# A change to a kernel

A Trainium2 kernel in Tile. Each change is traced through the code before it is run; then its result is given, and at the end why.

## The inputs

From the reference program:

~~~python
D_MODEL = 1024
BATCH = 1
SEQ = 512
DEPTH = 2
N_BRANCHES = 4
BRANCH_WIDTH = D_MODEL // N_BRANCHES
DIFF_HEADS = 4
DIFF_V_DIM = BRANCH_WIDTH // DIFF_HEADS
DIFF_QK_DIM = DIFF_V_DIM // 2
Q_BLOCK = 128
POOL_WINDOWS = (2, 4, 8, 16)
POOL_GROUP_WIDTH = BRANCH_WIDTH // 4
SCONV_WIDTH = 3
DELTA_HEADS = 4
DELTA_DK = BRANCH_WIDTH // DELTA_HEADS
DELTA_DV = BRANCH_WIDTH // DELTA_HEADS
DELTA_CONV_WIDTH = 5
DELTA_CHUNK = 64
D_FF = 2816
N_EXPERTS = 8
TOP_K = 2
D_FF_EXPERT = 2816
MOE_BLOCK = 128
N_ADA = 6
EPS = 1e-6
IN_SPLITS = (
    DIFF_HEADS * DIFF_QK_DIM, DIFF_HEADS * DIFF_QK_DIM,
    DIFF_HEADS * DIFF_QK_DIM, DIFF_HEADS * DIFF_QK_DIM,
    DIFF_HEADS * DIFF_V_DIM,
    BRANCH_WIDTH,
    BRANCH_WIDTH, BRANCH_WIDTH, BRANCH_WIDTH,
    DELTA_HEADS * DELTA_DK, DELTA_HEADS * DELTA_DK,
    DELTA_HEADS * DELTA_DV, DELTA_HEADS * DELTA_DV,
    2 * DELTA_HEADS, 2 * DELTA_HEADS,
)
IN_COLS = sum(IN_SPLITS)
F32 = jnp.float32
~~~

The reference program's inputs, by name, type and shape:

~~~text
x: float32 [1, 512, 1024]
c: float32 [1, 1024]
ada_w: float32 [2, 1024, 6144]
ada_b: float32 [2, 6144]
norm_mix_pre: float32 [2, 1024]
norm_mix_post: float32 [2, 1024]
norm_ffn_pre: float32 [2, 1024]
norm_ffn_post: float32 [2, 1024]
w_in: float32 [2, 1024, 2832]
diff_lambda: float32 [2, 4, 32]
diff_subln: float32 [2, 64]
pool_w: float32 [2, 4, 64, 64]
pool_scale: float32 [2, 256]
sconv_w: float32 [2, 3, 256]
delta_conv_w: float32 [2, 5, 768]
delta_a_log: float32 [2, 2, 4]
delta_dt_bias: float32 [2, 2, 4]
delta_norm: float32 [2, 64]
w_branch: float32 [2, 4, 256, 1024]
w_merge: float32 [2, 4, 1024, 1024]
b_merge: float32 [2, 4, 1024]
w_o: float32 [2, 1024, 1024]
ffn_w_gate: float32 [1, 1024, 2816]
ffn_w_up: float32 [1, 1024, 2816]
ffn_w_down: float32 [1, 2816, 1024]
router_w: float32 [1, 1024, 8]
router_b: float32 [1, 8]
moe_w_gate: float32 [1, 8, 1024, 2816]
moe_w_up: float32 [1, 8, 1024, 2816]
moe_w_down: float32 [1, 8, 2816, 1024]
~~~

## The kernel

This version passes the check below. Parts that the changes do not touch are left out, as marked.

~~~python
import math
from contextlib import ExitStack
import numpy as np
import concourse.bass as bass
import concourse.tile as tile
from concourse import mybir
FT = mybir.dt.float32
FR = mybir.dt.float32r
I32 = mybir.dt.int32
AF = mybir.ActivationFunctionType
OP = mybir.AluOpType
AX = mybir.AxisListType
PS = bass.MemoryType.PSUM
P = 128
T = 512
D = 1024
KT = D // P
NL = 2
F = 2816
NF = F // P
NE = 8
EPS = 1e-6
SLOPES = [2.0 ** (-2.0 * (h + 1)) for h in range(4)]
LINIT = [0.8 - 0.6 * math.exp(-0.3 * l) for l in range(NL)]
QSCALE = 32 ** -0.5
CAPS = [208, 192, 192, 192, 160, 128, 64, 64]
MOST = [2 * T // max(2, r + 1) for r in range(NE)]
# ... lines 28 to 34 stand in the diff
             ("cb", 1024), ("dz", 2560), ("q", 0), ("k", 256), ("va", 512)]
NWIN = len(WIN_ORDER)
WQ = 8
HS = [slice(0, T // 2), slice(T // 2, T)]
V_OFF = {}
_n = 0
for _name, _w in [("c", KT), ("ada_b", NL * 6 * KT), ("mix_pre", NL * KT), ("mix_post", NL * KT),
                  ("ffn_pre", NL * KT), ("ffn_post", NL * KT), ("b_merge", NL * 4 * KT), ("pool_scale", NL * 2),
                  ("sconv_w", NL * 2 * 3), ("dconv_w", NL * 6 * 5), ("subln", NL), ("dnorm", NL),
                  ("a_log", NL * 8), ("dt_bias", NL * 8), ("lam", NL * 128), ("router_b", NE)]:
    V_OFF[_name] = _n
    _n += _w
NV = _n
WB = 1280
HB = T // 2
FILL_G = 2
FILL_S = 3
FILL_A = 1
MRAW = 8
# ... lines 54 to 60 stand in the diff
FILL_T = 2
PARTS = ((0, 6), (6, 11))
KEEP = 3
FILL_B = 6
FILL_R = 2
FILL_F = 4
WAIT0 = (2, 3, 2, 3)
WAIT1 = (2, 3, 2, 3)
WAIT3 = (2, 3, 2, 3)
WAIT2 = (4, 5, 4, 5)
SUM_AT = 0
CST = [("ident", 128), ("ones", 128), ("tri", 128), ("neg", 128), ("edge", 32), ("bd2", 2), ("tok", 4), ("em8", 8),
       ("e8", 8)]
MCST = [("b1", 8), ("cap8", 8), ("wr", NW), ("wb", NW), ("e16", NW), ("lt16", NW * NW)]
NCST, NMCST = (sum(w for _, w in c) for c in (CST, MCST))
C_AT = {n: (c is MCST, sum(w for _, w in c[:i]), w) for c in (CST, MCST) for i, (n, w) in enumerate(c)}
def shape_constants():
# ... lines 78 to 83 left out
    put("ident", np.eye(P))
# ... lines 85 to 91 left out
    for half in range(2):
        for t in range(2):
            w = (2, 4, 8, 16)[2 * t + half]
            tt = np.concatenate([np.arange(8), np.arange(T - 8, T)])
            lo = np.clip(tt - w // 2, 0, T)
            hi = np.clip(tt + w // 2, 0, T)
            edge[64 * half:64 * half + 64, t] = w / (hi - lo)
# ... lines 99 to 103 left out
    put("b1", np.tile(np.array(BASE)[None] + 1, (P, 1)))
    put("cap8", np.tile(np.array(CAPS)[None], (P, 1)))
    pad = NW - len(WINDOWS)
    put("wr", np.tile(np.array([w[0] for w in WINDOWS] + [NE] * pad)[None], (P, 1)))
# ... lines 108 to 121 left out
def lay(inp):
# ... lines 123 to 175 left out
    gu = np.stack([g, u], 5)
# ... lines 177 to 180 left out
class Enc:
    def __init__(self, ctx, tc, a, out):
# ... lines 183 to 187 left out
        self.ps = self.es_ps.enter_context(tc.tile_pool(name="psum", bufs=1, space=PS))
        self.small = pool("small", 4)
        self.vec = self.cp.tile([P, NV], FT, name="vec")
        nc.sync.dma_start(self.vec, a["vec"])
        self.xp = pool("xp", 1)
        self.x = None
        self.cst = self.cp.tile([P, NCST], FT, name="cst")
        self.ident = self.C("ident")
# ... lines 196 to 201 left out
        self.pinned, self.last = False, {}
# ... lines 203 to 216 left out
    def chunk(self, src, width, keep=None):
# ... lines 218 to 238 left out
    def split(self, src, hname, lname, pool, bufs=None, shape=None):
# ... lines 240 to 243 left out
        self.nc.vector.tensor_tensor(l, src, h, op=OP.subtract)
# ... lines 245 to 248 left out
    def mm3(self, out, W, X, start, stop):
        t = self.nc.tensor
        t.matmul(out, W[0], X[0], start=start, stop=False)
        t.matmul(out, W[0], X[1], start=False, stop=False)
        self.last_mm = t.matmul(out, W[1], X[0], start=False, stop=stop).ins
# ... lines 254 to 270 left out
        self.acc = [self.bp.tile([P, T], FT, name="bt", bufs=2) for _ in range(2)]
        self.ht, self.sq = [self.bp.tile([P, T], FT, name="bo", bufs=2) for _ in range(2)]
# ... lines 273 to 281 left out
    def g_rstd(self, acc, scale, eps, wait=(2, 3)):
        nc = self.nc
        for _ in range(wait[0]):
# ... lines 285 to 293 left out
        for _ in range(wait[1]):
            yield
        R = self.pt()
# ... lines 297 to 302 left out
    def load_x(self, src, pool=None):
# ... lines 304 to 308 left out
    def g_pre(self, hv, acc, a, b, wait=(2, 3)):
        nc, s = self.nc, HS[hv]
        R = yield from self.g_rstd(acc, 1.0 / D, EPS, wait)
# ... lines 312 to 327 left out
    def g_post(self, hv, epsmul, to=None, nxt=None, wait=(2, 3, 2, 3)):
        nc, s = self.nc, HS[hv]
        R = yield from self.g_rstd(self.acc[0][:, s], 1.0 / D, EPS * epsmul, wait[:2])
# ... lines 331 to 340 left out
        if nxt:
            yield from self.g_pre(hv, acc, *nxt, wait[2:])
# ... lines 343 to 350 left out
    def g_proj(self, W, X=None):
        X = X or self.h
# ... lines 353 to 366 left out
    def proj(self, W, X=None):
        return self.drain(self.g_proj(W, X))
    def proj_half(self, W, hv):
        p = [self.mm(), self.mm()]
        for k in range(KT):
            X = [x[:, HS[hv]] for x in self.h[k]]
# ... lines 373 to 378 left out
        for _ in range(n):
# ... lines 380 to 385 left out
    def mark(self, ins):
        self.last[ins.ins.engine] = ins.ins
# ... lines 388 to 390 left out
    def set_fill(self, *gens, then=(), beside=(), every=3, after=0):
        assert self.filler is None
        side = (x for g in beside for x in g)
        self.ahead = True
        def run():
            for g in gens:
                yield from g
            self.ahead = False
            n = 0
            for g in then:
                for _ in g:
                    n += 1
                    if n % every == 0 and n >= after:
                        next(side, 0)
                    yield 1
            for _ in side:
                yield 1
        self.filler = run()
# ... lines 409 to 414 left out
    def g_bg(self, l):
# ... lines 416 to 457 left out
        pg = self.pt()
# ... lines 459 to 465 left out
        G, E, EK, EL = (sm(n) for n in ("G", "E", "EK", "EL"))
# ... lines 467 to 475 left out
    def g_conv(self, l, name, nz):
        nc = self.nc
        self.z[name] = z = []
        W = self.win(l, name)
# ... lines 480 to 567 left out
    def delta_mats(self, di):
# ... lines 569 to 599 left out
        R = dp.tile([P, 8, 2, 2, 64], FT, name="KQ").rearrange("p c a b t -> p (c a b) t")
# ... lines 601 to 637 left out
    def delta_group(self, g):
# ... lines 639 to 643 left out
        R, Mt = dl["R"], dl["Mt"]
# ... lines 645 to 654 left out
        nc.scalar.activation(Q, p, AF.Copy, scale=-1.0)
# ... lines 656 to 674 left out
        for si in range(2):
            s_ = 2 * g + si
            pair = slice(0, 4, 3) if si == 0 else slice(1, 3)
# ... lines 678 to 693 left out
            po = four()
# ... lines 695 to 724 left out
            sq = self.tmp.tile([P, 8, 64], FT, name="bt", bufs=2)
# ... lines 726 to 735 left out
        o = [self.tmp.tile([P, T], FT, name="bo", bufs=2) for _ in range(2)]
# ... lines 737 to 751 left out
    def g_dz(self, l):
        if l == 0:
            W = self.win(l, "dz")
            for m, p in enumerate((yield from self.g_proj(W))):
                self.dz_tile(m, slice(0, T), p, self.tmp.tile([P, T], FT, name="bt", bufs=2))
    def g_pool(self, l):
        nc = self.nc
        W = self.win(l, "pin")
# ... lines 760 to 796 left out
            o = self.tmp.tile([P, T], FT, name="bo", bufs=2)
# ... lines 798 to 800 left out
    def g_sconv(self, l):
        nc = self.nc
        pads = []
        W = self.win(l, "cc")
# ... lines 805 to 809 left out
        W = self.win(l, "cx")
# ... lines 811 to 821 left out
        W = self.win(l, "cb")
# ... lines 823 to 829 left out
    def start(self):
        nc, ap = self.nc, self.atp
        def sq(k):
            t = self.bp.tile([P, T], FT, name="bo", bufs=2)
# ... lines 834 to 836 left out
        a = self.bp.tile([P, T], FT, name="bt", bufs=2)
# ... lines 838 to 848 left out
        R = self.pt()
# ... lines 850 to 853 left out
        A = self.cp.tile([P, KT], FT, name="sc01")
        pq, pk = [[self.mm() for _ in range(2)] for _ in range(2)]
        pv = [self.pt() for _ in range(2)]
        for q in range(4):
# ... lines 858 to 883 left out
            for kk in range(2):
                k = 2 * q + kk
                t = self.bp.tile([P, T], FT, name="bo", bufs=2)
# ... lines 887 to 891 left out
                st, sp = k == 0, k == KT - 1
# ... lines 893 to 900 left out
    def attn_in(self, l):
# ... lines 902 to 938 left out
                t = self.bp.tile([P, T], FT, name="bo", bufs=2)
# ... lines 940 to 945 left out
        else:
            for name in ("q", "k", "dz"):
                qk(name, 0)
            W = self.win(l, "va")
# ... lines 950 to 970 left out
    def attention(self, l):
# ... lines 972 to 977 left out
        for pr in range(2):
            AT = []
            for hh in range(2):
# ... lines 981 to 983 left out
                at = ap.tile([P, 4, T], FT, name=f"AT{hh}", bufs=1)
                AT.append(at)
                hs = slice(32 * h, 32 * h + 32)
                for qb in range(4):
                    qs = slice(qb * P, qb * P + P)
                    ex, sm = [], self.small.tile([P, 2], FT, name="asum")
# ... lines 990 to 1020 left out
            sq = self.tmp.tile([P, T], FT, name="bt", bufs=2)
# ... lines 1022 to 1031 left out
            rb = self.tmp.tile([P, T], FT, name="bt", bufs=2).rearrange("p (a b c) -> p a b c", a=4, b=2)
# ... lines 1033 to 1036 left out
            oo = self.tmp.tile([P, T], FT, name="bo", bufs=2)
            nc.vector.scalar_tensor_tensor(oo, o, g, pR, op0=OP.mult, op1=OP.mult)
            self.oa.append(self.osplit(oo, 0, pr))
    def g_merge(self, l, i, o, first):
# ... lines 1041 to 1045 left out
        for j in range(4):
            W = self.chunk(self.a["w_gb"][(l * 4 + i) * 4 + j], 256)
            for mm, p in enumerate((yield from self.g_proj(W[:KT]))):
# ... lines 1049 to 1059 left out
                if first:
                    self.mg.append(self.xp.tile([P, T], FT, name=f"x{m}", bufs=1))
                    nc.vector.scalar_tensor_tensor(self.mg[m], th, 1.0, pb, op0=OP.add, op1=OP.mult)
                else:
                    t = self.tmp.tile([P, T], FT, name="bt", bufs=2)
                    nc.vector.scalar_tensor_tensor(t, th, 1.0, pb, op0=OP.add, op1=OP.mult)
                    nc.gpsimd.tensor_tensor(self.mg[m], self.mg[m], t, op=OP.add)
    def mixer(self, l, ada, late, to):
        nc, tc = self.nc, self.tc
        self.lay = l
        with ExitStack() as es:
            self.op = es.enter_context(tc.tile_pool(name=f"op{l}", bufs=1))
            self.tmp = self.bp
            with ExitStack() as es2:
# ... lines 1074 to 1085 left out
                self.set_fill(*[part[c] for c in FILL_ORD],
                              then=[self.g_merge(l, 0, self.oa, True), self.g_pool_out(l), self.g_oc(), self.g_merge(l, 1, self.ob, False),
                                    self.g_merge(l, 2, self.oc, False), self.g_merge(l, 3, None, False)],
                              beside=ad, every=ADA_E, after=ADA_AT)
                self.attention(l)
                self.end_gens()
            with ExitStack() as es2:
                self.dp = es2.enter_context(tc.tile_pool(name=f"dp{l}", bufs=1))
                with tc.tile_pool(name=f"dt{l}", bufs=1) as self.di:
                    self.delta_tm(l)
                with tc.tile_pool(name=f"dj{l}", bufs=1) as self.di:
                    self.delta_kq(l)
                self.dq = es2.enter_context(tc.tile_pool(name=f"dq{l}", bufs=1))
                with tc.tile_pool(name=f"dk{l}", bufs=1) as di:
                    self.delta_mats(di)
                with tc.tile_pool(name=f"dg{l}", bufs=1) as self.dg:
# ... lines 1102 to 1115 left out
            if l == NL - 1:
                with tc.tile_pool(name="hr", bufs=1) as hr:
# ... lines 1118 to 1131 left out
    def ffn(self, ada, to, nxt):
        nc = self.nc
        with self.tc.tile_pool(name="ff", bufs=1) as fp:
# ... lines 1135 to 1150 left out
            for hv in range(2):
                for j in range(2):
                    p = []
                    for n in "gu":
                        W = kept.get((n, j))
                        if W is None:
                            ks = keep.get((n, j))
                            W = self.chunk(self.a[f"ffn_{n}"][j], 256, self.parts(fp, ks) if ks else None)
# ... lines 1159 to 1167 left out
            for n, (j0, j1) in enumerate(PARTS):
                nf = 2 * (j1 - j0)
                act_tiles(nf, 4 if n == 0 else 0)
                for j in range(max(j0, 2), j1):
                    self.fill(FILL_F)
                    G = self.chunk(self.a["ffn_g"][j], 256)
# ... lines 1174 to 1176 left out
                if j1 < NF // 2:
                    for q in range(2):
                        ps = [self.pt() for _ in range(4)]
                        for j in range(j0, j1):
                            self.fill(2)
                            W = self.chunk(self.a["ffn_d"][j, :, q * D:q * D + D], 512)
# ... lines 1183 to 1205 left out
            spare = [([f"k{i}" for i in range(4)], 1), ([f"a{x}{f}" for f in (10, 11) for x in "HL"], 1),
                     (["sl", "sl", "sy", "sy"], 2)][:KEEP]
            for hv in range(2):
                for q in range(2):
                    ps = [self.pt() if hv == 0 else self.mm() for _ in range(2)]
                    for j in range(j0, j1):
                        W = kept.get((q, j))
                        if W is None:
# ... lines 1214 to 1217 left out
                            W = self.chunk(self.a["ffn_d"][j, :, q * D:q * D + D], 512, ks)
                            if ks:
                                kept[q, j] = W
                        for k in range(2):
                            f = 2 * (j - j0) + k
                            X = [x[:, HS[hv]] for x in act[f]]
# ... lines 1224 to 1230 left out
                        if q == 1 and j == j0 + SUM_AT:
                            self.drain(g_sum(hv, 0, first))
                    first = ps
# ... lines 1234 to 1238 left out
        for k4 in range(2):
# ... lines 1240 to 1245 left out
    def tm_rstd(self, src, eps, out=None, both=False):
# ... lines 1247 to 1250 left out
            t = self.bp.tile([P, T], FT, name="bo", bufs=2)
# ... lines 1252 to 1262 left out
    def tokens_out(self, hr, wo, gain, a, b):
        nc, t = self.nc, self.nc.tensor
        G, A, B = (self.st.tile([P, WB], FT, name="raw", bufs=3)[:, :D] for _ in range(3))
# ... lines 1266 to 1279 left out
        self.Ry, self.lo = self.cp.tile([P, 4], FT, name="Ry"), self.cp.tile([P, 4, 8], FT, name="lo")
        def turn(b):
            for k4 in range(2):
                q = self.pt()
                for kk in range(4):
                    t.transpose(q[:, kk * P:kk * P + P], self.x[4 * k4 + kk][:, b * P:b * P + P], self.ident)
                nc.scalar.activation(self.xT[2 * b + k4], q, AF.Copy)
        def parts():
            return [self.st.tile([P, WB], FR, name=f"w{x}", bufs=2)[:, :T] for x in "HL"]
# ... lines 1289 to 1318 left out
            y[b, i] = self.bp.tile([P, T], FT, name="bt", bufs=2)
# ... lines 1320 to 1340 left out
        def residual(b, p):
            R = self.tm_rstd(p, 4.0 * EPS, self.Ry[:, b:b + 1])
# ... lines 1343 to 1346 left out
        def logits(b):
            R, lo = self.Rt[:, b:b + 1], self.lo[:, b]
# ... lines 1349 to 1352 left out
        def norm(b):
            h = (hr if b % 2 else self.st).tile([P, D], FT, name="ada", bufs=1)
            R = self.Rt[:, b:b + 1]
# ... lines 1356 to 1366 left out
        for b in range(4):
            def step(i, k, p):
                if b == 0 and k % 2:
                    old_part(4 * i + k // 2)
                at = 8 * i + k
# ... lines 1372 to 1397 left out
    def route(self, mp, mk):
        nc = self.nc
        room = [mp.tile([P, T], FT, name=f"cc{i}", bufs=1) for i in range(2)]
# ... lines 1401 to 1408 left out
        tt = nc.vector.tensor_tensor
        red = nc.vector.tensor_reduce
        lo = self.lo
# ... lines 1412 to 1427 left out
        A = mk.tile([P, 4, 8], FR, name="rA")
        tt(A, oh[0], oh[1], op=OP.add)
# ... lines 1430 to 1434 left out
        nc.tensor.matmul(ppv, ltri, A, start=True, stop=False)
# ... lines 1436 to 1461 left out
        W, ps = t(4, 8), t(4)
        tt(W, lo, bc(mx[0]), op=OP.subtract)
        nc.scalar.activation(W, W, AF.Exp)
        red(ps, W, axis=AX.X, op=OP.add)
        nc.vector.reciprocal(ps, ps)
        tt(W, W, bc(ps), op=OP.mult)
        tt(W, W, A, op=OP.mult)
        red(ps, W, axis=AX.X, op=OP.add)
        nc.vector.reciprocal(ps, ps)
        tt(W, W, bc(ps), op=OP.mult)
# ... lines 1472 to 1475 left out
        return dict(key=keyR, pw=pwR, ids=ids, cr=cr, ints=ints)
    def windows(self, R, mk):
        nc = self.nc
        b0, b1 = (self.bp.tile([P, T], FT, name="bo", bufs=2) for _ in range(2))
        c = lambda x, n, m: x[:, n:n + m]
        s2 = lambda x, n, m: c(x, n, NW * m).rearrange("p (a b) -> p a b", a=NW)
        tt = nc.vector.tensor_tensor
        red = nc.vector.tensor_reduce
        act, wc, we, wn = (c(b0, i * NW, NW) for i in range(4))
        nw = c(b0, 4 * NW, 1)
        sel, q = s2(b0, 128, 8), s2(b0, 256, 8)
        tt(sel, self.C("wr").unsqueeze(2).to_broadcast([P, NW, 8]), self.C("e8")[:, None, :].to_broadcast([P, NW, 8]),
           op=OP.is_equal)
        for dst, src in ((wc, R["cr"]), (we, R["ids"])):
            tt(q, sel, src[:, None, :].to_broadcast([P, NW, 8]), op=OP.mult)
# ... lines 1491 to 1498 left out
        tt(sel, sel, row(act), op=OP.mult)
        tab = [mk.tile([P, NW], FT, name=f"ktab{i}") for i in range(3)]
        for dst, src in zip(tab, (self.C("wr"), we, self.C("wb"))):
            tt(q, sel, row(src), op=OP.mult)
# ... lines 1503 to 1507 left out
    def gu(self):
        return self.ps.tile([P, 2, T], FT, name="gu", bufs=2)
    def spare(self, k):
        return self.xp.tile([P, T], FT, name=f"x{k}", bufs=1)
    @staticmethod
    def blocks(cap):
        return [(0, cap, 1)] if cap <= P else [(0, P, 1), (P, cap - P, 2 if cap - P <= 64 else 1)]
    def slots(self, pool, keycol, cap):
        OH = pool.tile([P, 4, 256], FR, name="OH", bufs=1)
        for b in range(4):
            self.nc.vector.tensor_scalar(OH[:, b, :cap], self.iota[:, :cap], keycol(b), None, op0=OP.is_equal)
        return OH
    def slot_info(self, pool, OH, pwcol):
        nc = self.nc
        tp = pool.tile([P, 4, 2], FT, name="tp", bufs=1)
        nc.vector.tensor_copy(tp[:, :, 0], self.C("tok"))
        nc.vector.tensor_copy(tp[:, :, 1], pwcol)
        p = self.gu()[:, 0]
        for b in range(4):
            nc.tensor.matmul(p[:, 0:2], OH[:, b, :P].bitcast(FT), tp[:, b], start=b == 0, stop=b == 3)
        ip = pool.tile([P, 2], FT, name="ip", bufs=1)
        nc.vector.tensor_copy(ip, p[:, 0:2])
        return ip
# ... lines 1531 to 1537 stand in the diff
        for c, (s0, m, _) in enumerate(bl):
            for b in range(4):
                nc.tensor.matmul(p[:m, 2 * c:2 * c + 2], OH[:, b, s0:s0 + m], self.tokr[:, b], start=b == 0, stop=b == 3)
        for c, (s0, m, _) in enumerate(bl):
            nc.vector.tensor_copy(ix[:m, c:c + 1], p[:m, 2 * c:2 * c + 1])
            x = pool.tile([P, D], FT, name="xg", bufs=2)
            nc.gpsimd.indirect_dma_start(out=x[:m], out_offset=None, in_=self.hd,
                                         in_offset=bass.IndirectOffsetOnAxis(ap=ix[:m, c:c + 1], axis=0))
            rows.append(x)
        if first:
            nc.gpsimd.memset(ix, 0)
            self.hold = ix[0:1, 0:1]
        for _ in range(GATHER_WAIT):
# ... lines 1551 to 1557 stand in the diff
                    nc.tensor.transpose(p[:, kk * 256 + s0:kk * 256 + s0 + m], rows[c][:m, k * P:k * P + P],
                                        self.ident[:m, :m])
# ... lines 1560 to 1566 stand in the diff
            yield
    def wnext(self, pool):
        self.wfetch(pool)
        return self.wready.pop(0)
    def wfetch(self, pool, n=2):
        while len(self.wready) < n and self.wseq:
            src, i, plain = self.wseq.pop(0)
            self.wready.append(self.wchunk(pool, src()(i), plain))
    def wchunk(self, pool, src, plain):
        self.nw += 1
        if self.wide and not plain and self.nw % (WIDE + 1) == 0:
            n = self.nw // (WIDE + 1) % 2 * 4
            r = [self.bp.tile([P, T], FT, name=f"f{n + i}", bufs=1) for i in range(4)]
            for i in range(4):
                self.nc.sync.dma_start(r[i], src[:, i * T:i * T + T])
        else:
            t = pool.tile([P, 2048], FT, name="mraw", bufs=MRAW)
            if self.hold is not None:
                self.nc.gpsimd.tensor_copy(t[0:1, 0:1], self.hold)
                self.hold = None
            self.nc.sync.dma_start(t, src)
# ... lines 1588 to 1591 left out
        for i in range(2):
            h = pool.tile([P, D], FR, name="mH", bufs=4)
            l = pool.tile([P, D], FR, name="mL", bufs=4)
            n = len(r) // 2
            for k in range(n):
                s = slice(k * D // n, (k + 1) * D // n)
                x = r[n * i + k]
                self.mark(self.nc.scalar.activation(h[:, s], x, AF.Copy))
                self.mark(self.nc.vector.tensor_tensor(l[:, s], x, h[:, s], op=OP.subtract))
            out.append((h, l))
        return out
    def gate_up(self, pool, e, j):
        nc, t = self.nc, self.nc.tensor
        X, n = e["X"], e["cap"]
        a = pool.tile([P, 2, 512], FR, name="ma", bufs=2)
        if n > P:
            pp = [self.gu(), self.gu()]
            for kh in range(2):
                W = self.wnext(pool)
                if kh and "OH" in e and e["base"] == BASE[ORDER[7]]:
                    self.fill()
                for i in range(2):
                    for k4 in range(4):
                        k = 4 * kh + k4
                        for f in range(2):
                            s = slice(k4 % 2 * T + i * 256 + f * P, k4 % 2 * T + i * 256 + f * P + P)
                            w = [x[:, s] for x in W[k4 // 2]]
                            t.matmul(pp[i][:, f, :2 * n], w[0], X[k][:, :, :n], start=k == 0, stop=False)
                            self.mark(t.matmul(pp[i][:, f, :n], w[1], X[k][:, 0, :n], start=False, stop=k == KT - 1))
            v = []
            for i in range(2):
                lo = self.spare(4 + i).rearrange("p (f s) -> p f s", f=2)[:, :, :n]
                nc.scalar.activation(lo, pp[i][:, :, n:2 * n], AF.Copy)
                x = self.spare(6 + i).rearrange("p (f s) -> p f s", f=2)[:, :, :n]
                nc.vector.tensor_tensor(x, pp[i][:, :, :n], lo, op=OP.add)
                v.append(x)
            s = self.bp.tile([P, T], FT, name="bt", bufs=2).rearrange("p (f s) -> p f s", f=2)[:, :, :n]
            nc.scalar.activation(s, v[0], AF.Silu)
            nc.vector.tensor_tensor(v[1], s, v[1], op=OP.mult)
            nc.scalar.activation(a[:, :, :n], v[1], AF.Copy)
            for s0, m, cp in self.blocks(n):
                at = self.low_at(n, s0, m)
                nc.vector.tensor_tensor(a[:, :, at:at + m], v[1][:, :, s0:s0 + m], a[:, :, s0:s0 + m], op=OP.subtract)
            return a
        pg = self.gu()[:, 0]
        for kh in range(2):
            W = self.wnext(pool)
# ... lines 1639 to 1654 stand in the diff
        nc.vector.tensor_tensor(y, s, v[:, 256:512], op=OP.mult)
# ... lines 1656 to 1686 stand in the diff
                        t.matmul(o[:2 * m], x, w[0], start=st, stop=False)
                        t.matmul(o[:2 * m], x, w[1], start=False, stop=sp)
                    else:
                        at = self.low_at(e["cap"], s0, m)
                        self.mm3(o[:m], (a[:, f, s0:s0 + m], a[:, f, at:at + m]), w, st, sp)
    def store(self, pool, e):
# ... lines 1693 to 1699 stand in the diff
                    nc.vector.tensor_tensor(yh, o[:m], t[:m], op=OP.add)
                elif h == 0:
                    nc.scalar.activation(yh, o[:m], AF.Copy)
                else:
                    nc.vector.tensor_copy(yh, o[:m])
                nc.gpsimd.dma_start(self.yd[e["base"] + s0:e["base"] + s0 + m, h * T:h * T + T], yh)
    def g_places(self, R, mk, mp):
        nc = self.nc
        tt = nc.vector.tensor_tensor
        sc = self.bp.tile([P, T], FT, name="bo", bufs=2)
# ... lines 1710 to 1720 left out
        tt(ok, ok, sel, op=OP.mult)
        tt(v(code), v(sel), con("b1"), op=OP.mult)
        q = t()
        tt(q, ok, key, op=OP.mult)
        tt(code, code, q, op=OP.add)
        yield
        nc.vector.scalar_tensor_tensor(low, sel, 4096.0, code, op0=OP.mult, op1=OP.subtract)
        hi, lo = t(4), t(4)
        red = nc.vector.tensor_reduce
        red(hi, v(code), axis=AX.X, op=OP.max)
        red(lo, v(low), axis=AX.X, op=OP.max)
        nc.vector.tensor_scalar(lo, lo, -1.0, 4096.0, op0=OP.mult, op1=OP.add)
        tt(ok, ok, pw, op=OP.mult)
        self.row, self.wrow = [], []
        def keep(name, i, w):
            a, b = mk.tile([P, 4], I32, name="i" + name), mk.tile([P, 4], FT, name="w" + name)
            nc.vector.tensor_copy(a, i)
            nc.vector.tensor_copy(b, w)
            self.row.append(a)
            self.wrow.append(b)
        self.info = mk.tile([P, 4, 4], FT, name="info")
        ws = []
        for n, x in (("lo", lo), ("hi", hi)):
            w = t(4)
            ws.append(w)
# ... lines 1746 to 1752 left out
        for n, x in enumerate((lo, *ws)):
# ... lines 1754 to 1756 left out
        tt(d, lo, hi, op=OP.subtract)
        tt(d, d, mine, op=OP.mult)
        tt(hi, hi, d, op=OP.add)
        tt(d, ws[1], mine, op=OP.mult)
        tt(d, ws[1], d, op=OP.subtract)
# ... lines 1762 to 1766 left out
    def g_xt(self):
        for b in range(4):
            for h in range(2):
                self.nc.sync.dma_start(self.xt[b * P:b * P + P, h * T:h * T + T], self.xT[2 * b + h])
            yield
    def g_out(self, pool, e):
# ... lines 1773 to 1775 left out
        bl = self.blocks(e["cap"])
# ... lines 1777 to 1779 left out
        for c, (s0, m, _) in enumerate(bl):
            for b in range(4):
                nc.tensor.matmul(p[:m, 4 * c:4 * c + 4], e["OH"][:, b, s0:s0 + m].bitcast(FT), self.info[:, b],
                                 start=b == 0, stop=b == 3)
# ... lines 1784 to 1789 left out
            t = pool.tile([P, 2 * D], FT, name="mraw", bufs=MRAW)
# ... lines 1791 to 1800 left out
        for b in range(4):
# ... lines 1802 to 1804 left out
            R = self.tm_rstd([half(f, 0), half(f, 1)], EPS)
# ... lines 1806 to 1815 left out
        for c, (s0, m, _) in enumerate(bl):
# ... lines 1817 to 1822 left out
        for c, (s0, m, _) in enumerate(bl):
# ... lines 1824 to 1832 left out
        for c, (s0, m, _) in enumerate(bl):
# ... lines 1834 to 1837 left out
    def finish(self, e):
        nc = self.nc
        for c, (s0, m, cp) in enumerate(self.blocks(e["cap"])):
# ... lines 1841 to 1845 left out
                    t = self.bp.tile([P, T], FT, name="bt", bufs=2)[:m]
                    nc.scalar.activation(t, o[m:2 * m], AF.Copy)
                    nc.vector.scalar_tensor_tensor(y[h], t, w, y[h], op0=OP.mult, op1=OP.add)
            R = self.tm_rstd(y, EPS)
# ... lines 1850 to 1855 left out
    def sum_rows(self, pool):
        nc = self.nc
        for b in range(4):
            for i in range(2):
                g = pool.tile([P, D], FT, name="xg", bufs=2)
                self.rows_of(g, self.yd, self.row[i][:, b:b + 1])
# ... lines 1862 to 1867 left out
    def all_rows(self, pool):
        nc = self.nc
        for b in range(4):
# ... lines 1871 to 1873 left out
            R = self.tm_rstd(f, EPS)
# ... lines 1875 to 1879 left out
    def g_gain(self, mk):
        g = self.scale_col(1, 5, "ffn_post", False)
        self.G = mk.tile([P, D], FT, name="G")
        for k4 in range(2):
            p = self.gu()[:, 0]
            for kk in range(4):
                k = 4 * k4 + kk
                self.nc.tensor.matmul(p[:, kk * P:kk * P + P], g[:, k:k + 1].to_broadcast([P, P]), self.ident, start=True,
                                      stop=True)
            self.nc.scalar.activation(self.G[:, k4 * T:k4 * T + T], p, AF.Copy)
            yield
    def moe(self):
        nc, tc = self.nc, self.tc
        with ExitStack() as es:
            mk = es.enter_context(tc.tile_pool(name="mk", bufs=1))
            self.mcst = mk.tile([P, NMCST], FT, name="mcst")
            nc.sync.dma_start(self.mcst, self.a["mcst"])
            keep = R = self.routed
            ints = R["ints"]
            self.es_ps.close()
            mw = es.enter_context(tc.tile_pool(name="mw", bufs=1))
            with tc.tile_pool(name="mps", bufs=1, space=PS) as self.ps:
                ex = {}
                def g_prepare(n):
# ... lines 1904 to 1916 stand in the diff
                        ex["tab"] = self.windows(R, mk)
# ... lines 1918 to 1947 stand in the diff
                tab = ex["tab"]
                self.wide = False
                self.f = [self.bp.tile([P, T], FT, name=f"f{k}", bufs=1) for k in range(KT)]
                n = nc.values_load(ints[0:1, 9 + NW:10 + NW], min_val=0, max_val=1)
                with tc.For_i(0, n):
                    self.store(mw, prev[0])
                    self.sum_rows(mw)
                with tc.For_i(0, n):
                    it = mk.tile([P, 1], FT, name="kit")
                    nc.vector.memset(it, 0.0)
                    n = nc.values_load(ints[0:1, 8 + NW:9 + NW], min_val=0, max_val=len(WINDOWS))
                    with tc.For_i(0, n) as i:
                        e = nc.sync.value_load(ints[0:1, bass.ds(i + 8, 1)], min_val=0, max_val=NE - 1)
                        w16 = mw.tile([P, NW], FT, name="w16")
                        m16 = mw.tile([P, NW], FT, name="m16")
                        cur = mw.tile([P, 2], FT, name="wcur")
                        m8 = mw.tile([P, 8], FT, name="m8")
                        nc.vector.tensor_scalar(m16, self.C("e16"), it, None, op0=OP.is_equal)
                        for j, t in enumerate((tab[0], tab[2])):
# ... lines 1967 to 1969 left out
                        kc = mw.tile([P, 2, 4], FT, name="wkc")
                        k32 = mw.tile([P, 4, 8], FT, name="wk32")
                        for j, n_ in enumerate(("key", "pw")):
                            nc.vector.tensor_tensor(k32, keep[n_], m8[:, None, :].to_broadcast([P, 4, 8]), op=OP.mult)
                            nc.vector.tensor_reduce(kc[:, j], k32, axis=AX.X, op=OP.add)
                        nc.vector.tensor_scalar(kc[:, 0], kc[:, 0], cur[:, 1:2], None, op0=OP.subtract)
                        nc.vector.tensor_scalar(it, it, 1.0, None, op0=OP.add)
                        OH = self.slots(mw, lambda b: kc[:, 0, b:b + 1], P)
                        ip = self.slot_info(mw, OH, kc[:, 1])
                        x = dict(X=[], cap=P)
                        self.drain(self.g_gather(mw, x, OH, P, 1))
                        src = lambda c: self.a["moe_w"][bass.ds(e * 33 + c, 1)].rearrange("a p m -> (a p) m")
                        self.wseq = [(lambda: src, c, False) for c in range(3 * nj)]
                        for j in range(nj):
                            self.down(mw, x, j, self.gate_up(mw, x, j))
                        o = self.bp.tile([P, T], FR, name="bt", bufs=2)
                        nc.vector.tensor_scalar(o, self.iota, ip[:, 0:1], None, op0=OP.is_equal)
                        for h in range(2):
                            y = self.spare(h)
                            nc.scalar.activation(y, x["po"][0][h], AF.Copy, scale=ip[:, 1:2])
                            yH, yL = (mw.tile([P, D], FR, name=f"m{n_}", bufs=4)[:, :T] for n_ in "HL")
                            nc.scalar.activation(yH, y, AF.Copy)
                            nc.vector.tensor_tensor(yL, y, yH, op=OP.subtract)
                            for b in range(4):
                                p = self.gu()[:, 0]
                                for k, part in enumerate((yH, yL)):
                                    nc.tensor.matmul(p, o[:, b * P:b * P + P], part, start=k == 0, stop=k == 1)
                                nc.vector.tensor_tensor(self.f[2 * b + h], self.f[2 * b + h], p, op=OP.add)
                    self.all_rows(mw)
    def run(self):
        nc, tc, ctx = self.nc, self.tc, self.ctx
        dr = ctx.enter_context(tc.tile_pool(name="dr", bufs=1, space=bass.MemoryType.DRAM))
        hp = ctx.enter_context(tc.tile_pool(name="hp", bufs=1))
        self.h = [[hp.tile([P, T], FR, name=f"h{x}{k}") for x in "HL"] for k in range(KT)]
        self.bp = ctx.enter_context(tc.tile_pool(name="bp", bufs=1))
        self.xd = dr.tile([P, KT * T], FT, name="xd")
        self.hd, self.xt = (dr.tile([T, D], FT, name=n) for n in ("hd", "xt"))
        self.yd = dr.tile([NROWS, D], FT, name="yd")
        es_st = ExitStack()
        self.st = es_st.enter_context(tc.tile_pool(name="st", bufs=2))
# ... lines 2010 to 2041 left out
~~~

## The check

Each version is built for the chip and then run in the instruction-level simulator with its race detector on. The run must end, and the outputs must be finite and agree with the reference within bounds. A version can fail by a data race, a semaphore race, a deadlock, NaN or inf, wrong values, a read of memory that it has not written, or a refusal by the build. The simulator fills memory that was never written with NaN and refuses most reads of bytes that still belong to an earlier tile. Tile gives a tile its slot at its first write; tiles of one tag take their slots in the order in which the code first writes them, while other ready work may be reordered; a deadlock over slots is found when the kernel is built.

## Change 1, to the kernel above

~~~diff
--- before.py
+++ after.py
@@ -28,7 +28,9 @@
 WINDOWS = [(r, b) for r in range(NE) for b in range(CAPS[r], MOST[r], P)]
 NW = 16
 assert len(WINDOWS) <= NW
-ORDER = [0, 7, 1, 6, 2, 5, 3, 4]
+UNITS = [(0,), (1, 7), (2, 6), (5,), (3,), (4,)]
+ORDER = [r for u in UNITS for r in u]
+SMALL = 64
 BASE = [sum(CAPS[q] for q in ORDER[:ORDER.index(r)]) for r in range(NE)]
 NROWS = sum(CAPS)
 WIN_ORDER = [("dk", 1792 + 256), ("dq", 1792), ("dv", 1792 + 512), ("pin", 768), ("cc", 1280), ("cx", 1536),
@@ -54,7 +56,7 @@
 WIDE = 3
 GATHER_WAIT = 2
 FILL_O = 2
-PINNED = (1, 7)
+PINNED = ((1, 7), (2, 6), (4,))
 FILL_ORD = "pbkzqsv"
 ADA_AT = 0
 ADA_E = 3
@@ -1531,7 +1533,8 @@
     def g_gather(self, pool, e, OH, cap, par, first=False, free=0):
         nc = self.nc
         bl = self.blocks(cap)
-        p = self.gu()[:, 0]
+        bank = lambda i: self.beside[:, 0] if self.beside is not None else self.gu()[:, i]
+        p = bank(0)
         X, ix = e["X"], pool.tile([P, 2], I32, name="ix", bufs=2)
         e["ix"] = ix
         rows = []
@@ -1551,7 +1554,7 @@
             yield
         spare = [self.mm() for _ in range(free)]
         for k2 in range(4):
-            p = spare[k2 % free] if free else self.gu()[:, k2 % 2]
+            p = spare[k2 % free] if free else bank(k2 % 2)
             for kk in range(2):
                 k = 2 * k2 + kk
                 for c, (s0, m, _) in enumerate(bl):
@@ -1560,7 +1563,19 @@
             for kk in range(2):
                 k = 2 * k2 + kk
                 o = p[:, kk * 256:kk * 256 + 256]
-                x = self.h[k][par][:, :2 * (64 if cap <= 64 else 256)].rearrange("p (i s) -> p i s", i=2)
+                if e.get("pair"):
+                    if cap <= SMALL:
+                        x = e["room"][:, k * SMALL:k * SMALL + cap]
+                        (nc.scalar.activation(x, o[:, :cap], AF.Copy) if kk else nc.vector.tensor_copy(x, o[:, :cap]))
+                    else:
+                        x = self.h[k][par]
+                        nc.scalar.activation(x[:, :cap], o[:, :cap], AF.Copy)
+                        for s0, m, _ in bl:
+                            at = self.low_at(cap, s0, m)
+                            nc.vector.tensor_tensor(x[:, at:at + m], o[:, s0:s0 + m], x[:, s0:s0 + m], op=OP.subtract)
+                    X.append(x)
+                    continue
+                x = self.h[k][par][:, :512].rearrange("p (i s) -> p i s", i=2)
                 nc.scalar.activation(x[:, 0, :cap], o[:, :cap], AF.Copy)
                 nc.vector.tensor_tensor(x[:, 1, :cap], o[:, :cap], x[:, 0, :cap], op=OP.subtract)
                 X.append(x)
@@ -1639,16 +1654,8 @@
             for k4 in range(4):
                 k = 4 * kh + k4
                 w = [x[:, k4 % 2 * T:k4 % 2 * T + T] for x in W[k4 // 2]]
-                if n <= 64:
-                    for i in range(2):
-                        t.matmul(pg, X[k], w[i], start=k == 0 and i == 0, stop=k == KT - 1 and i == 1)
-                else:
-                    self.mm3(pg, (X[k][:, 0, :n], X[k][:, 1, :n]), w, k == 0, k == KT - 1)
+                self.mm3(pg, (X[k][:, 0, :n], X[k][:, 1, :n]), w, k == 0, k == KT - 1)
         v = pg[:n]
-        if n <= 64:
-            lo, v = self.spare(4)[:n], self.spare(5)[:n]
-            nc.scalar.activation(lo, pg[n:2 * n], AF.Copy)
-            nc.vector.tensor_tensor(v, pg[:n], lo, op=OP.add)
         s = self.bp.tile([P, T], FT, name="bt", bufs=2)[:n, :256]
         nc.scalar.activation(s, v[:, 0:256], AF.Silu)
         y = self.spare(6)[:n, :256]
@@ -1656,31 +1663,121 @@
         pav = pg[:, 0:2 * n].rearrange("p (f s) -> p f s", f=2)
         for f in range(2):
             nc.tensor.transpose(pav[:, f], y[:, f * P:f * P + P], self.ident[:n, :n])
-        if n <= 64:
-            a = a.bitcast(FT)
         nc.scalar.activation(a[:, :, :n], pav, AF.Copy)
-        if n > 64:
-            nc.vector.tensor_tensor(a[:, :, n:2 * n], pav, a[:, :, :n], op=OP.subtract)
+        nc.vector.tensor_tensor(a[:, :, n:2 * n], pav, a[:, :, :n], op=OP.subtract)
         return a
+    def pair_gate_up(self, pool, e):
+        nc, t = self.nc, self.nc.tensor
+        X, n = e["X"], e["cap"]
+        (s0, m0, _), (s1, m1, _) = self.blocks(n)
+        l0 = self.low_at(n, s0, m0)
+        A = self.gu()
+        p0, p1 = A[:, 0], A[:, 1]
+        for kh in range(2):
+            W = self.wnext(pool)
+            for k4 in range(4):
+                k = 4 * kh + k4
+                w = [x[:, k4 % 2 * T:k4 % 2 * T + T] for x in W[k4 // 2]]
+                st, sp = k == 0, k == KT - 1
+                self.mm3(p0, (X[k][:, :m0], X[k][:, l0:l0 + m0]), w, st, sp)
+                t.matmul(p1[:2 * m1], X[k][:, s1:s1 + 2 * m1], w[0], start=st, stop=False)
+                self.mark(t.matmul(p1[:2 * m1], X[k][:, s1:s1 + 2 * m1], w[1], start=False, stop=sp))
+        y = self.spare(6)
+        v = self.spare(4)[:m1]
+        nc.scalar.activation(v, p1[m1:2 * m1], AF.Copy)
+        s = self.bp.tile([P, T], FT, name="bt", bufs=2)[:m0, :256]
+        nc.scalar.activation(s, p0[:m0, 0:256], AF.Silu)
+        nc.vector.tensor_tensor(v, p1[:m1], v, op=OP.add)
+        nc.vector.tensor_tensor(y[:m0, 0:256], s, p0[:m0, 256:512], op=OP.mult)
+        s = self.bp.tile([P, T], FT, name="bt", bufs=2)[:m1, :256]
+        nc.scalar.activation(s, v[:, 0:256], AF.Silu)
+        nc.vector.tensor_tensor(y[:m1, 256:512], s, v[:, 256:512], op=OP.mult)
+        a = pool.tile([P, 2, 512], FR, name="ma", bufs=2)
+        def turn():
+            pav = p0[:, 0:2 * n].rearrange("p (f s) -> p f s", f=2)
+            for f in range(2):
+                t.transpose(pav[:, f, :m0], y[:m0, f * P:f * P + P], self.ident[:m0, :m0])
+                self.mark(t.transpose(pav[:, f, s1:n], y[:m1, 256 + f * P:256 + f * P + P], self.ident[:m1, :m1]))
+            nc.scalar.activation(a[:, :, :n], pav, AF.Copy)
+            for b0, m, _ in self.blocks(n):
+                at = self.low_at(n, b0, m)
+                nc.vector.tensor_tensor(a[:, :, at:at + m], pav[:, :, b0:b0 + m], a[:, :, b0:b0 + m], op=OP.subtract)
+        return a, turn
+    def small_gate_up(self, pool, e):
+        nc, t = self.nc, self.nc.tensor
+        X, n, p = e["X"], e["cap"], self.beside[:, 0]
+        for kh in range(2):
+            W = self.wnext(pool)
+            for k4 in range(4):
+                k = 4 * kh + k4
+                o = 64 * (k % 2)
+                self.mark(t.matmul(p[o:o + n], X[k], W[k4 // 2][:, k4 % 2 * T:k4 % 2 * T + T], start=k < 2, stop=k >= KT - 2))
+        v = self.spare(7)[:n]
+        nc.scalar.activation(v, p[64:64 + n], AF.Copy)
+        nc.vector.tensor_tensor(v, p[:n], v, op=OP.add)
+        s = self.bp.tile([P, T], FT, name="bt", bufs=2)[:n, :256]
+        nc.scalar.activation(s, v[:, 0:256], AF.Silu)
+        nc.vector.tensor_tensor(v[:, 256:512], s, v[:, 256:512], op=OP.mult)
+        def turn():
+            a = pool.tile([P, 2, SMALL], FT, name="sa", bufs=1)[:, :, :n]
+            pav = p[:, :2 * n].rearrange("p (f s) -> p f s", f=2)
+            for f in range(2):
+                self.mark(t.transpose(pav[:, f], v[:, 256 + f * P:256 + f * P + P], self.ident[:n, :n]))
+            nc.scalar.activation(a, pav, AF.Copy)
+            return a
+        return turn
+    def small_down(self, pool, e, j, a):
+        t, n = self.nc.tensor, e["cap"]
+        o = self.beside[:, 1]
+        W = self.wnext(pool)
+        for f in range(2):
+            for h in range(2):
+                self.mark(t.matmul(o[64 * h:64 * h + n], a[:, f], W[f][:, h * T:h * T + T],
+                                   start=j == 0 and f == 0, stop=j == NF // 2 - 1 and f == 1))
+    def small_store(self, e):
+        nc, n = self.nc, e["cap"]
+        y = self.bp.tile([P, T], FT, name="bo", bufs=2)
+        nc.scalar.activation(y, self.beside[:, 1], AF.Copy)
+        for h in range(2):
+            nc.gpsimd.dma_start(self.yd[e["base"]:e["base"] + n, h * T:h * T + T], y[64 * h:64 * h + n])
+    def pair(self, pool, big, small, begun):
+        nj = NF // 2
+        self.beside = self.gu()
+        turn_small = a0 = None
+        for j in range(nj + 1):
+            if j < nj:
+                a, turn = self.pair_gate_up(pool, big)
+            if j:
+                sa = turn_small()
+                self.down(pool, big, j - 1, a0, 2)
+                if j == nj:
+                    self.store(pool, big)
+            if j < nj:
+                turn()
+                turn_small = self.small_gate_up(pool, small)
+            if j:
+                self.small_down(pool, small, j - 1, sa)
+            if j == 0:
+                begun()
+            a0 = a
+        self.small_store(small)
+        self.beside = None
     @staticmethod
     def low_at(n, s0, m):
         return n if s0 else 2 * n - m
-    def down(self, pool, e, j, a):
+    def down(self, pool, e, j, a, fills=1):
         t = self.nc.tensor
         bl = self.blocks(e["cap"])
         if j == 0:
             e["po"] = [[self.mm() for _ in range(2)] for _ in bl]
         W = self.wnext(pool)
         for f in range(2):
-            if f:
+            if f or fills > 1:
                 self.fill()
             st, sp = j == 0 and f == 0, j == NF // 2 - 1 and f == 1
             for c, (s0, m, cp) in enumerate(bl):
                 for h in range(2):
                     o = e["po"][c][h]
-                    if e["cap"] <= 64:
-                        self.mark(t.matmul(o[:m], a[:, f, :m], W[f][:, h * T:h * T + T], start=st, stop=sp))
-                        continue
                     w = [x[:, h * T:h * T + T] for x in W[f]]
                     if cp == 2:
                         x = a[:, f, s0:s0 + 2 * m]
@@ -1693,7 +1790,7 @@
         nc = self.nc
         for c, (s0, m, cp) in enumerate(self.blocks(e["cap"])):
             for h in range(2):
-                o, yh = e["po"][c][h], self.spare(2 * c + h)[:m]
+                o, yh = e["po"][c][h], self.spare((0, 1, 3, 0)[2 * c + h])[:m]
                 if cp == 2:
                     t = self.bp.tile([P, T], FT, name="bo", bufs=2)
                     nc.scalar.activation(t[:m], o[m:2 * m], AF.Copy)
@@ -1904,13 +2001,16 @@
                     r = ORDER[n]
                     e = nc.sync.value_load(ints[0:1, r:r + 1], min_val=0, max_val=NE - 1)
                     src = lambda i: self.a["moe_w"][bass.ds(e * 33 + i, 1)].rearrange("a p m -> (a p) m")
-                    ex[n] = dict(X=[], cap=CAPS[r], src=src, base=BASE[r])
+                    u = [r in u for u in UNITS].index(True)
+                    ex[n] = dict(X=[], cap=CAPS[r], src=src, base=BASE[r], pair=len(UNITS[u]) == 2)
+                    if ex[n]["pair"] and CAPS[r] <= SMALL:
+                        ex[n]["room"] = self.spare((2, 5)[u % 2])
                     if n == 0:
                         self.wfetch(mw, 1)
                     OH = ex[n]["OH"] = self.slots(mw, lambda b: keep["key"][:, b, r:r + 1], CAPS[r])
                     yield
-                    yield from self.g_gather(mw, ex[n], OH, CAPS[r], n % 2, n == 0,
-                                             4 if n == 0 else 2 if CAPS[ORDER[n - 1]] <= P else 0)
+                    yield from self.g_gather(mw, ex[n], OH, CAPS[r], u % 2, n == 0,
+                                             4 if n == 0 else 2 if u and len(UNITS[u - 1]) == 1 and CAPS[UNITS[u - 1][0]] <= P else 0)
                 def g_windows():
                     with ExitStack() as es2:
                         self.behind(es2)
@@ -1918,30 +2018,62 @@
                     yield
                 nj = NF // 2
                 self.wready, self.wseq, self.nw, self.wide = [], [], 0, True
-                for t in range(NE * nj + 1):
-                    for tt, i in ((t, 0), (t, 1), (t - 1, 2)):
-                        if 0 <= tt < NE * nj:
-                            self.wseq.append((lambda n=tt // nj: ex[n]["src"], 3 * (tt % nj) + i,
-                                              i == 2 and CAPS[ORDER[tt // nj]] <= 64))
+                self.beside = None
+                first = [ORDER.index(u[0]) for u in UNITS]
+                def want(n, j, i):
+                    self.wseq.append((lambda: ex[n]["src"], 3 * j + i, CAPS[ORDER[n]] <= SMALL))
+                tail = None
+                for n, u in zip(first, UNITS):
+                    if len(u) == 2 and tail is not None:
+                        want(*tail)
+                        tail = None
+                    for j in range(nj + (len(u) == 2)):
+                        for i in range(2):
+                            if j < nj:
+                                want(n, j, i)
+                        if len(u) == 2:
+                            if j:
+                                want(n, j - 1, 2)
+                            for i in range(2):
+                                if j < nj:
+                                    want(n + 1, j, i)
+                            if j:
+                                want(n + 1, j - 1, 2)
+                        else:
+                            if tail is not None:
+                                want(*tail)
+                            tail = n, j, 2
+                if tail is not None:
+                    want(*tail)
                 self.drain(g_prepare(0))
                 prev = None
-                more = {0: lambda: [self.g_gain(mk), g_windows(), self.g_xt()], 1: lambda: [self.g_places(R, mk, mw)],
-                        7: lambda: [self.g_out(mw, ex[7])]}
-                for n in range(NE):
-                    self.pinned = n in PINNED
-                    for j in range(nj):
-                        a = self.gate_up(mw, ex[n], j)
+                more = {(0,): lambda: [self.g_gain(mk), g_windows(), self.g_xt()], UNITS[1]: lambda: [self.g_places(R, mk, mw)],
+                        UNITS[-1]: lambda: [self.g_out(mw, ex[7])]}
+                for i, (n, u) in enumerate(zip(first, UNITS)):
+                    self.pinned = u in PINNED
+                    after = [n + len(u) + k for k in range(len(UNITS[i + 1]))] if i + 1 < len(UNITS) else []
+                    def begun(u=u, after=after):
+                        gens = [g_prepare(m) for m in after]
+                        gens += more[u]() if u in more else []
+                        if gens:
+                            self.set_fill(*gens)
+                    if len(u) == 2:
                         if prev is not None:
-                            pe, pj, pa = prev
-                            self.down(mw, pe, pj, pa)
-                            if pj == nj - 1:
-                                self.store(mw, pe)
-                        if j == 0:
-                            gens = [g_prepare(n + 1)] if n + 1 < NE else []
-                            gens += more[n]() if n in more else []
-                            if gens:
-                                self.set_fill(*gens)
-                        prev = ex[n], j, a
+                            self.down(mw, *prev)
+                            self.store(mw, prev[0])
+                            prev = None
+                        self.pair(mw, ex[n], ex[n + 1], begun)
+                    else:
+                        for j in range(nj):
+                            a = self.gate_up(mw, ex[n], j)
+                            if prev is not None:
+                                pe, pj, pa = prev
+                                self.down(mw, pe, pj, pa, 1 + (len(after) > 1))
+                                if pj == nj - 1:
+                                    self.store(mw, pe)
+                            if j == 0:
+                                begun()
+                            prev = ex[n], j, a
                     self.end_fill()
                 self.down(mw, *prev)
                 self.finish(prev[0])
~~~

### Trace

1. The hunks, in order.
 - ORDER becomes [0, 1, 7, 2, 6, 5, 3, 4], cut into UNITS of one or two ranks. PINNED now names units.
 - `g_gather`: banks come from `self.beside` if it is set. Pair units get new X layouts, with `e["room"]` for caps up to SMALL.
 - `gate_up` loses its n <= 64 branches.
 - New `pair_gate_up`, `small_gate_up`, `small_down`, `small_store` and `pair` use tags gu, x4, x6, x7, bt, bo, ma and sa.
 - `down` gains `fills`. `store` takes spares (0, 1, 3, 0).
 - `g_prepare` picks `room` from x2 or x5 and uses `u % 2` as `par`.
 - `moe` rebuilds the weight sequence `wseq` and the unit loop.

2. ORDER and BASE. The `first` list is 0, 1, 3, 5, 6, 7. ORDER[7] is 4, so `ex[7]` in `g_out` and `BASE[ORDER[7]]` in `gate_up` still name the last rank. NROWS is a sum and does not change.

3. Layout of a big pair member, cap 192. Blocks are (0, 128, 1) and (128, 64, 2). `low_at(192, 0, 128)` is 256 and `low_at(192, 128, 64)` is 192. High parts lie in columns 0 to 191, the low part of block 1 in 192 to 255, and that of block 0 in 256 to 383. `X[k][:, s1:s1 + 2 * m1]` is 128 to 255, high then low, so `p1[m1:2 * m1]` is the low product. `h` has 512 columns. The layout closes.

4. Weight order. At j = 0 a pair consumes big gate chunks 0 and 1, then small gate chunks 0 and 1. At j = 1 it consumes two big gate chunks, big down 0, two small gate chunks, small down 0. `want` appends exactly that, and at j = 11 only the two downs. Before a pair, `want(*tail)` matches `self.down(mw, *prev)`. Single units append two gate chunks and then the tail, as the loop runs. The sequences agree.

5. Does gather traffic in `beside[:, 0]` destroy the small rank's sums? In a pair the fills run inside `self.down`, after `turn_small()` has read the transposes and before the next `small_gate_up`. In `g_gather` the token matmuls are read by `tensor_copy` into `ix` before a yield, and the transposes are evacuated in the same step of k2. No live sum is in that bank at a fill. This closes.

6. Small rank in PSUM. `p[o:o + n]` with o = 0 or 64 writes different quadrants, and `start=k < 2` is the first matmul in each. The Trainium skill's PSUM page limits the clearing of has_written bits to the bank and the quadrants written, so the two chains do not clear each other. `small_down` uses rows 64 * h of `beside[:, 1]` in the same way.

7. Slots of `room`. The line is `ex[n]["room"] = self.spare((2, 5)[u % 2])`, and `spare(k)` is `self.xp.tile([P, T], FT, name=f"x{k}", bufs=1)`: one slot for each name. Rank 7 is in unit 1, so u % 2 = 1 and its room is x5. Rank 6 is in unit 2 and gets x2. Question: who else takes x5 while rank 7's room is live?

8. Rank 7 is prepared during unit 0. `after` for unit 0 is [1, 2], and `begun()` at j = 0 sets `g_prepare(1)` and then `g_prepare(2)` as the first fill generators. Unit 0 has cap 208, above P, so `gate_up` takes `lo = self.spare(4 + i)` for i = 0, 1: x4 and x5, again in every j from 0 to 10. Each call is a new tile of tag x5.

9. Counting fills. Unit 0 calls `self.down(mw, pe, pj, pa, 1 + (len(after) > 1))`, so `fills` is 2 and each down calls `self.fill()` twice, from j = 1 on. Taking one generator step for each call, `g_prepare(1)` yields once after `slots`, twice for GATHER_WAIT and four times for k2: 7 steps. `g_prepare(2)` then takes steps 8 (slots), 9 and 10 (waits), and 11 to 14 (k2). Step 11 writes `e["room"][:, k * SMALL:k * SMALL + cap]` for k = 0 and 1, the room's first write. Fills 11 and 12 belong to the down at j = 6. Gate-ups for j = 7, 8, 9 and 10 follow. The body of `fill` is partly left out; a call that advances more steps brings the write earlier still, and 20 calls fall inside the unit.

10. The cycle. At j = 7, `lo = self.spare(5)` has its first write after the room's first write, so it needs the x5 slot from the room tile. That tile is released only after its last reader, `t.matmul(p[o:o + n], X[k], ...)` in `small_gate_up` at j = 10 of unit 1. Can these readers run ahead of unit 0's gate-up? `small_gate_up` writes `self.beside`, a gu tile. `gate_up` in unit 0 takes two gu tiles, `pp = [self.gu(), self.gu()]`, and gu has bufs=2. `pp[1]` of j = 7 cannot be released until `nc.scalar.activation(lo, pp[1][:, :, n:2 * n], AF.Copy)` has read it, and that activation waits for x5. Unit 0's later gu tiles are first written before `beside`, in tag order. So `beside` waits for `pp`, `pp` waits for x5, x5 waits for the room, and the room waits for `beside`. No reordering of other ready work breaks this.

11. Correction check on step 10: is the room perhaps the one meant to sit outside unit 0's spares? `store` uses x0, x1, x3 and x0, so x2 is free through unit 0, while the pair itself uses x4, x6 and x7. Rank 7 receives x5, not x2, by the index `u % 2` with u = 1. For rank 6, x2 during unit 1 meets no other user, so that half closes.

12. Remaining places. During unit 0 the gather takes banks from `self.gu()`, as `beside` is None then; those tiles are written and read within one step. In the pair, `A` is kept across `down` until `turn()`, with `beside` in the other gu slot; `g_gather` avoids gu there. Lines of `g_places` are left out, so whether it takes a gu tile cannot be told. `sa` with bufs=1 is read by `small_down` j - 1 before `turn_small()` writes the next one, so it closes. The `store` spare (0, 1, 3, 0) uses x0 twice in sequence, which only serializes.

13. Weighing. The x5 cycle of steps 7 to 10 needs no unlucky schedule: the room is first written around j = 6 of unit 0, and four more `gate_up` calls ask for the same single slot. Slots are settled when the kernel is built, so this comes before any value is computed. Nothing else found would fail earlier. The forecast is a deadlock over the slot of x5, reported by the build.

Verdict before the run: it deadlocks (chance of passing: 4 in 100).

### Result

The version deadlocked.

~~~text
DeadlockException: Deadlock detected!
Tile x5_15390 (needed by I-15391, InstActivation from kernel.py::1639) is waiting for a slot of tag 'x5' (without tag= or offset=, a tile's tag is its name) of pool 'xp' (bufs=1); all of that tag's slots are held by x5_14970.
Tile gu_15568 (needed by I-15569, InstMatmult from kernel.py::1984) is waiting for a slot of tag 'gu' (without tag= or offset=, a tile's tag is its name) of pool 'mps' (bufs=2); all of that tag's slots are held by gu_15301, gu_15456.
Tile mH_15615 (needed by I-15617, InstActivation from kernel.py::1614) is waiting for a slot of tag 'mH' (without tag= or offset=, a tile's tag is its name) of pool 'mw' (bufs=4); all of that tag's slots are held by mH_15501, mH_15505, mH_15557, mH_15561.
Tile mraw_16051 (needed by I-16052, InstDMACopy from kernel.py::1602) is waiting for a slot of tag 'mraw' (without tag= or offset=, a tile's tag is its name) of pool 'mw' (bufs=8); all of that tag's slots are held by mraw_15659, mraw_15715, mraw_15779, mraw_15887, mraw_15927, mraw_15975, mraw_16005, mraw_16045.
If the tiles on a line above must be live at the same time, raise bufs= for their tag or give some of them another tag.
  line 2169, in kernel: with tile.TileContext(nc) as tc, ExitStack() as ctx:
~~~

## Trying a fix

Steps 7 to 11 found it. The message's first line has x5_15390, the `lo` written by the activation at kernel.py::1639, waiting while x5_14970, rank 7's room, holds the only slot. The repair must give that room a tag unused by unit 0's `gate_up`: x2. Rank 6 then takes x5, which pair code leaves free.

~~~diff
--- before.py
+++ after.py
@@ -2005,5 +2005,5 @@
                     ex[n] = dict(X=[], cap=CAPS[r], src=src, base=BASE[r], pair=len(UNITS[u]) == 2)
                     if ex[n]["pair"] and CAPS[r] <= SMALL:
-                        ex[n]["room"] = self.spare((2, 5)[u % 2])
+                        ex[n]["room"] = self.spare((5, 2)[u % 2])
                     if n == 0:
                         self.wfetch(mw, 1)
~~~

Rank 7's room sits in x2 through units 0 and 1, where the printed spares are x0, x1, x3 and x4 to x7. Rank 6's room takes x5 after unit 0's last `lo`, and the pairs use only x4, x6 and x7 besides the store's. No space is added. The main risk is a fault that this deadlock hid, likely a gu tile in the left-out lines of `g_places` while `beside` and `A` hold both slots; that wait should end at `turn()`. A pass is more likely than not. Chance of passing: 68 in 100.

The patched version passed the check.

The pass confirms that rank 7's room in x5 was the fault and that the likely risk over `g_places`, a guess at left-out lines, stops nothing; the patched version was not run on a chip. The patch cures the fault for the check, keeping units, pairs and prefetch. It gives up nothing printed; rank 6's room in `x5` now waits for the last read of unit 0's `lo`, which comes earlier in the code. Giving the rooms tags of their own would also break the cycle, but only if there were space for them.

## Why change 1 failed

The rule that decides comes from the check's text: a tile gets its slot at its first write, and tiles of one tag are first written in code order. With `bufs=1`, a room kept into the next unit shuts out every later writer of its tag until the room's last read, and here that read waits for unit 0's writers.

Before the change, the gathered operand of every rank lay in `self.h[k][par]`, outside the `spare` tags, and `gate_up` kept its spares only as scratch within one call.

On a chip. The build stops while the instructions are being ordered, so no program exists and nothing reaches a chip.

The trace in hindsight. The forecast was right. Steps 7 to 10 decided it: tag x5, its users in unit 0, the fill count and the cycle.

Step 9 rested on the left-out body of `fill`, taken as one generator step a call. The message fits that: room first written at j = 6, x5 stuck at j = 7, and step 15, the first of `g_gain`, in the `down` of j = 8. The `gu` tile reported as stuck is that one, which comes before the `beside` that step 10 follows.

Step 12 left open whether `g_places` takes a `gu` tile; the patched version, with the same lines there, settles that it does not block the build.

To carry over. When a change parks a prefetched operand in a single-slot scratch tag, list every writer of that tag from the operand's first write to its last read, including the unit that runs while the prefetch happens. A writer that the last read has to wait for closes a cycle; any other only waits. Check the index at the unit where it is first used.
